# A change to a kernel

A Trainium2 kernel in Tile. Each change is traced through the code before it is run; then its result is given, and at the end why.

## The inputs

From the reference program:

~~~python
D_MODEL = 1024
BATCH = 1
SEQ = 1024
DEPTH = 1
MIX_WIDTH = D_MODEL
ATT_WIDTH = MIX_WIDTH // 2
GMLP_WIDTH = MIX_WIDTH - ATT_WIDTH
ATT_HEAD_DIM = 64
N_ATT_HEADS = ATT_WIDTH // ATT_HEAD_DIM
N_GMLP_GROUPS = 8
GMLP_GROUP_DIM = GMLP_WIDTH // N_GMLP_GROUPS
CHUNK = 128
Q_BLOCK = 128
D_FF = 2816
CONV_WIDTH = 3
EPS = 1e-6
Q_END = ATT_WIDTH
K_END = 2 * ATT_WIDTH
V_END = 3 * ATT_WIDTH
U_END = V_END + GMLP_WIDTH
G_END = U_END + GMLP_WIDTH
IN_COLS = G_END + N_ATT_HEADS
kernel_name = "fox_gmlp_convffn_hybrid"
_drawn_inputs = setup_inputs
def setup_inputs(seed: int = 0) -> dict:
    key = jax.random.key(seed)
    ks = jax.random.split(key, 16)
    f32 = jnp.float32
    x = jax.random.normal(ks[0], (BATCH, SEQ, D_MODEL), f32)
    norm_mix_g = 1.0 + 0.02 * jax.random.normal(ks[1], (DEPTH, D_MODEL), f32)
    w_in = jax.random.normal(ks[2], (DEPTH, D_MODEL, IN_COLS), f32) * D_MODEL ** -0.5
    b_forget = 2.0 + 0.5 * jax.random.normal(ks[3], (DEPTH, N_ATT_HEADS), f32)
    gmlp_norm_g = 1.0 + 0.02 * jax.random.normal(ks[4], (DEPTH, GMLP_WIDTH), f32)
    w_spatial = jax.random.normal(ks[5], (DEPTH, N_GMLP_GROUPS, CHUNK, CHUNK), f32) * CHUNK ** -0.5
    b_spatial = 1.0 + 0.1 * jax.random.normal(ks[6], (DEPTH, N_GMLP_GROUPS, CHUNK), f32)
    w_out = jax.random.normal(ks[7], (DEPTH, MIX_WIDTH, D_MODEL), f32) * MIX_WIDTH ** -0.5
    norm_ffn_g = 1.0 + 0.02 * jax.random.normal(ks[8], (DEPTH, D_MODEL), f32)
    w_up = jax.random.normal(ks[9], (DEPTH, D_MODEL, 2 * D_FF), f32) * D_MODEL ** -0.5
    conv_w = jax.random.normal(ks[10], (DEPTH, CONV_WIDTH, 2 * D_FF), f32) * CONV_WIDTH ** -0.5
    conv_b = 0.01 * jax.random.normal(ks[11], (DEPTH, 2 * D_FF), f32)
    w_down = jax.random.normal(ks[12], (DEPTH, D_FF, D_MODEL), f32) * D_FF ** -0.5
    norm_final_g = 1.0 + 0.02 * jax.random.normal(ks[13], (D_MODEL,), f32)
    return {"x": x, "norm_mix_g": norm_mix_g, "w_in": w_in, "b_forget": b_forget,
            "gmlp_norm_g": gmlp_norm_g, "w_spatial": w_spatial, "b_spatial": b_spatial,
            "w_out": w_out, "norm_ffn_g": norm_ffn_g, "w_up": w_up, "conv_w": conv_w,
            "conv_b": conv_b, "w_down": w_down, "norm_final_g": norm_final_g}
def setup_inputs(seed=0):
    import zlib
    import numpy as np
    out = dict(_drawn_inputs(seed))
    spreads = {}
    factors = {'norm_mix_g': 3.543,
     'gmlp_norm_g': 8.0,
     'norm_ffn_g': 4.552,
     'conv_b': 22.153,
     'norm_final_g': 7.537}
    for name, (base, spread) in spreads.items():
        noise = np.random.default_rng([zlib.crc32(name.encode()), seed]).standard_normal(out[name].shape)
        drawn = base * np.exp(spread * noise) if base else spread * noise
        out[name] = __import__('jax').numpy.asarray(drawn.astype(out[name].dtype))
    for name, factor in factors.items():
        out[name] = (out[name] * factor).astype(out[name].dtype)
    return out
~~~

## The kernel

This version passes the check below. Parts that the changes do not touch are left out, as marked.

~~~python
from contextlib import ExitStack
import concourse.bass as bass
import concourse.tile as tile
from concourse import mybir
from concourse.masks import make_identity
from concourse._compat import with_exitstack
F32 = mybir.dt.float32
F32R = mybir.dt.float32r
BF16 = mybir.dt.bfloat16
AF = mybir.ActivationFunctionType
ALU = mybir.AluOpType
AX = mybir.AxisListType
P = 128
EPS = 1e-6
BIG = 3.0e38
NFF = 22
WARM = 11
FILLS = {(-1, j): 1 for j in (5, 3, 2)} | {(h, s): 1 for h in range(6) for s in ((0, 2, 4) if h == 0 else (1, 4))}
FCFG = ("b", 4, 4)
C_G1, C_BS, C_CW = 0, 8, 16
C_CB = C_CW + 44 * 3
C_N = C_CB + 44
class Line:
    def __init__(self, eng, tc):
        self.eng, self.tc, self.on, self.last = eng, tc, False, None
# ... lines 26 to 31 left out
            def behind(*args, **kw):
                r = f(*args, **kw)
                after(self.tc, r, floor)
                return r
            return behind
        def call(*args, **kw):
            r = f(*args, **kw)
            if self.last is not None:
                after(self.tc, r, self.last)
            self.last = r
            return r
        return call
def after(tc, later, earlier):
    tc.add_manual_dep(later.ins, earlier.ins.name, mybir.DependencyInfo(
        mybir.DependencyClass.NoSync, mybir.DependencyReason.DATA), reason="order")
@with_exitstack
def block_kernel(ctx: ExitStack, tc: tile.TileContext, xT, xtok, wuv, wv0, wv1, wqk, cpk, bfv,
# ... lines 49 to 51 left out
    cst = ctx.enter_context(tc.tile_pool(name="cst", bufs=1))
    sml = ctx.enter_context(tc.tile_pool(name="sml", bufs=4))
    early = tc.alloc_tile_pool(name="early", bufs=1)
    raws = tc.alloc_tile_pool(name="raws", bufs=1, side="right")
    late = tc.alloc_tile_pool(name="late", bufs=1, side="right")
    drm = ctx.enter_context(tc.tile_pool(name="drm", bufs=1, space=bass.MemoryType.DRAM))
    FILL = FILLS
    FTAG, FB, BB = FCFG
    psa = tc.alloc_tile_pool(name="psa", bufs=4, space=bass.MemoryType.PSUM)
    uid = [0]
    def nm(s):
        uid[0] += 1
        return f"{s}_{uid[0]}"
    BUFS = {"x1": 2, "x2": 2, "t3": 1, "t2": 1, "t01": 1, "V": 4, "H": 4, "wy": 2, "gg": 2,
            "pt": 3, "G": 4, "A": 2, "whl": 4, "raw": 4}
    LATE = ("A", "G", "whl", "pt")
    def sb(tag, shape, dt=F32):
        return (raws if tag == "raw" else late if tag in LATE else early).tile(shape, dt, tag=tag, bufs=BUFS[tag], name=nm(tag))
    def bank():
        return psa.tile([P, 512], F32, tag="b", bufs=BB, name=nm("pb"))
    def fbank():
        return psa.tile([P, 512], F32, tag=FTAG, bufs=FB, name=nm("pf"))
    def sbank():
        return psa.tile([P, 512], F32, tag="s", name=nm("ps"))
    def f32(ap):
        return ap.bitcast(F32)
    cp = cst.tile([P, C_N], F32, name="cp")
    g1 = cst.tile([P, 8], F32, name="g1")
    act.dma_start(out=g1, in_=cpk[:, C_G1:C_G1 + 8])
    bs = cp[:, C_BS:C_BS + 8]
    eps = cst.tile([P, 1], F32, name="eps")
    one = cst.tile([P, 1], F32, name="one")
    lim = cst.tile([P, 1], F32, name="lim")
    dve.memset(eps, EPS)
    warm = sb("gg", [P, 512], BF16)
    dve.memset(warm, 0.0)
    act.activation(lim, eps, AF.Copy)
    wps = sbank()
    for _ in range(WARM):
# ... lines 91 to 93 left out
    ident = cst.tile([P, P], F32, name="ident")
    make_identity(nc, ident)
    maskb = cst.tile([P, P], BF16, name="maskb")
    pool.memset(maskb, 0.0)
    pool.affine_select(out=maskb, in_=maskb, pattern=[[-1, P]], compare_op=ALU.is_ge,
                       fill=BIG, base=0, channel_multiplier=1)
    pad = cst.tile([P, 17], F32, name="pad")
    dve.memset(pad, 0.0)
    zf = cst.tile([P, 8, 17], F32, name="zf")
    rstd1 = cst.tile([P, 8], F32, name="rstd1")
    ss1 = cst.tile([P, 8], F32, name="ss1")
    qd = drm.tile([8, 2, 64, 1024], F32, name="qd")
    kd = drm.tile([8, 2, 64, 1024], F32, name="kd")
    rbd = drm.tile([8, P], F32, name="rbd")
    ncr = drm.tile([8, 1024], F32, name="ncr")
    ncd = drm.tile([2, 8, 1024], F32, name="ncd")
    oned = drm.tile([2, 1024], F32, name="oned")
    vd = drm.tile([2, P, 4, 256], F32, name="vd")
    hpd = drm.tile([8, P, 1024], F32, name="hpd")
    h2d = drm.tile([8, P, 1024], F32, name="h2d")
    hx = drm.tile([NFF // 2, 8, P, 512], F32, name="hx")
    rsd = drm.tile([8, 8, P], F32, name="rsd")
    def split_w(src, hl, hi_eng="act", lo_eng="dve"):
        h, l = hl
        if hi_eng == "act":
            act.copy(h, src)
        elif hi_eng == "pool":
            pool.tensor_copy(h, src)
        else:
            dve.tensor_copy(h, src)
        eng = dve if lo_eng == "dve" else pool
        return eng.tensor_tensor(out=l, in0=src, in1=f32(h), op=ALU.subtract)
    gates = {}
    def behind(inst, key):
        if key in gates:
            after(tc, inst, gates[key])
    def xset(tags):
        return [sb(t, [P, 2, 2, 512], F32R) for t in tags]
    RAW = {n: [sb(t, [P, 2, 512]) for t in tags] for n, tags in (
        ("x21", ("V", "V")), ("x11", ("H", "H")), ("x22", ("x1", "x2")), ("x12", ("t3", "t2")))}
    XS = {n: xset(tags) for n, tags in (("B11", ("V", "V")), ("T2", ("H", "H")), ("B21", ("x1", "x2")))}
    def xs(n, hl, k):
        return XS[n][k // 2][:, hl, k % 2, :]
    def x2(n, hl, j):
        return XS[n][j][:, hl, :, :]
    def gk(k):
        return g1[:, k:k + 1]
    def xr(n, k):
        return RAW[n][k // 2][:, k % 2, :]
    def load_x(n, k, row, hf):
        sp.dma_start(out=xr(n, k), in_=xT[row * P:(row + 1) * P, hf * 512:hf * 512 + 512])
    lo, hi = slice(0, 512), slice(512, 1024)
    RTAG = ("wy", "wy", "whl", "whl", "whl", "whl")
    rn = [0]
    def ring(dt=F32R, n=512):
        rn[0] += 1
        return sb(RTAG[(rn[0] - 1) % 6], [P, 2, n], dt)
    def psq(tag):
        return psa.tile([P, 512], F32, tag="s" if tag in "ab" else "b", bufs=4, name=nm("q" + tag))
    def own(n, src, k, row):
        act.activation(xs(n, 0, k), src, AF.Copy, scale=gk(row))
        dve.scalar_tensor_tensor(out=xs(n, 1, k), in0=src, scalar=gk(row), in1=f32(xs(n, 0, k)),
                                 op0=ALU.mult, op1=ALU.subtract)
    def hl_of(n, j, src):
        act.copy(x2(n, 0, j), src)
        dve.tensor_tensor(out=x2(n, 1, j), in0=src, in1=f32(x2(n, 0, j)), op=ALU.subtract)
    tj = sb("G", [P, 2, 2, 512])
    tmp = [[sb("pt", [P, 2, 512]) for _ in range(3)], [sb("t01", [P, 2, 512]), tj[:, 0], tj[:, 1]]]
    ua = [sb("raw", [P, 2, 512]) for _ in range(4)]
    gb = []
    for k in range(4):
        load_x("x11", k, k, 0)
        sp.dma_start(out=ua[k][:, 0, :], in_=wuv[k, :, 0, :])
    sp.dma_start(out=cp, in_=cpk)
    for k in range(4):
        load_x("x21", k, 4 + k, 0)
        sp.dma_start(out=ua[k][:, 1, :], in_=wuv[k, :, 1, :])
    for k in range(4):
        load_x("x12", k, k, 1)
    for k in range(4):
        load_x("x22", k, 4 + k, 1)
    wl = sb("A", [P, 3, 2, 264])
    for k in range(3):
        sp.dma_start(out=wl[:, k], in_=wv0[k])
    wl3 = [sb("gg", [P, 264]) for _ in range(2)]
    for i in range(2):
        sp.dma_start(out=wl3[i], in_=wv0[3, :, i, :])
    for p_ in range(2):
        t = sb("G", [P, 2, 2, 512])
        for j in range(2):
            sp.dma_start(out=t[:, j], in_=wuv[2 * p_ + j, :, 2:4, :])
            gb.append(t[:, j])
    vgt = [sb("G", [P, 4, 512]) for _ in range(2)]
    ut = [sb("A", [P, 4, 512]) for _ in range(2)]
    def tsplit(src, gate=None, n=512, tag=None):
        w = sb(tag, [P, 2, n], F32R) if tag else ring(n=n)
        d = split_w(src, (w[:, 0], w[:, 1]))
        if gate:
            behind(d, gate)
        return w
    def tmul(banks, w, n, k, first, apart=False, ms_=range(4), own=True):
        ops = [(m, c) for m in ms_ for c in range(3)]
        for m, c in sorted(ops, key=lambda o: (o[1] > 0, o)) if apart else ops:
            ms = slice(m * P, (m + 1) * P)
            xi, wi = ((0, 0), (0, 1), (1, 0))[c]
            pe.matmul(banks[m], xs(n, xi, k)[:, ms], w[:, wi, :], start=(first and k == 0 and c == 0 and (own or m % 2 == 0)),
                      stop=(k == 3 and c == 2), skip_group_check=True)
    def tprod(banks, src, n, first):
        for k in range(4):
            tmul(banks, tsplit(src(k)), n, k, first)
    def gelu(t, tt):
        act.activation(t, t, AF.Gelu_apprx_tanh, scale=rstd1[:, tt:tt + 1])
    B = [bank() for _ in range(4)]
    S = [sbank() for _ in range(4)]
    act.on = dve.on = True
    for k in range(4):
        own("B11", xr("x11", k), k, k)
        tmul(B, tsplit(ua[k][:, 0, :]), "B11", k, True, apart=(k == 0))
    for k in range(4):
        own("B21", xr("x21", k), k, 4 + k)
        tmul(S, tsplit(ua[k][:, 1, :]), "B21", k, True)
    for m in range(4):
        act.copy(vgt[0][:, m, :], B[m])
    for j in range(2):
        dve.tensor_tensor(out=tmp[j][0], in0=RAW["x11"][j], in1=RAW["x12"][j], op=ALU.subtract)
    def half(banks):
        return [b[:, 0:264] for b in banks]
    def values_low(k):
        for i, n in ((0, "B11"), (1, "B21")):
            tmul(half(B), tsplit(wl[:, k, i, :] if k < 3 else wl3[i], n=264), n, k, i == 0)
    def keep(banks, hf):
        t = ring(F32).rearrange("p a (b c) -> p (a b) c", c=256)
        for m in range(4):
            act.copy(t[:, m, :], banks[m][:, 0:256])
            act.copy(zf[:, 4 * hf + m, 0:8], banks[m][:, 256:264])
        sp.dma_start(out=vd[hf], in_=t)
    def t2_of(j):
        t1, t2, t3 = tmp[j]
        for c in range(2):
            k = 2 * j + c
            act.activation(t3[:, c], xr("x22", k), AF.Copy, scale=gk(4 + k))
            dve.scalar_tensor_tensor(out=t2[:, c], in0=t1[:, c], scalar=gk(k), in1=t3[:, c],
                                     op0=ALU.mult, op1=ALU.add)
    values_low(0)
    t2_of(0)
    values_low(1)
    t2_of(1)
    hl_of("T2", 0, tmp[0][1])
    hl_of("T2", 1, tmp[1][1])
    values_low(2)
    for m in range(4):
        dve.tensor_tensor(out=ut[0][:, m, :], in0=S[m], in1=vgt[0][:, m, :], op=ALU.add)
    values_low(3)
    xq = sb("A", [P, 2, 1024])
    def squares(*tts):
        for tt in tts:
            t = xq[:, tt % 2, :]
            sp.dma_start(out=t, in_=xtok[tt * P:(tt + 1) * P, :])
            act.activation(t, t, AF.Square, accum_out=ss1[:, tt:tt + 1])
    s2 = []
    def sum23(k):
        a11, a21, a22 = ua[k][:, 0, :], gb[k][:, 0, :], gb[k][:, 1, :]
        s2.append(sb("gg", [P, 512]))
        dve.tensor_tensor(out=a11, in0=a21, in1=a11, op=ALU.add)
        dve.tensor_tensor(out=s2[k], in0=a11, in1=a22, op=ALU.add)
    def sum4(k):
        a12 = ua[k][:, 1, :]
        dve.tensor_tensor(out=a12, in0=s2[k], in1=a12, op=ALU.add)
    sum23(0)
    sum23(1)
    squares(0)
    tmul(S, tsplit(s2[0]), "T2", 0, True)
    tmul(S, tsplit(s2[1]), "T2", 1, True)
    squares(1, 2)
    for k in (2, 3):
        sum4(k - 2)
        sum23(k)
    for k in (2, 3):
        tmul(S, tsplit(s2[k]), "T2", k, True)
        squares(*((3,) if k == 2 else ()))
    keep(B, 0)
    squares(4)
    B, S = S, B
    for k in range(4):
        dve.scalar_tensor_tensor(out=xr("x12", k), in0=xr("x12", k), scalar=gk(k), in1=tmp[k // 2][2][:, k % 2],
                                 op0=ALU.mult, op1=ALU.subtract)
    XS["T3"] = xset(("x1", "x2"))
    for j in range(2):
        hl_of("T3", j, RAW["x12"][j])
        for k in (2 * j, 2 * j + 1):
            tmul(S, tsplit(ua[k][:, 0, :]), "T3", k, True)
        if j == 0:
            squares(5)
    for w in gb:
        dve.tensor_tensor(out=w[:, 0, :], in0=w[:, 0, :], in1=w[:, 1, :], op=ALU.add)
    XS["T1"] = xset(("H", "H"))
    for k in range(4):
        if k == 3:
            for m in range(4):
                dve.tensor_tensor(out=ut[1][:, m, :], in0=B[m], in1=vgt[0][:, m, :], op=ALU.subtract)
        own("T1", tmp[k // 2][0][:, k % 2], k, k)
        if k in (1, 2):
            squares(5 + k)
    for k in range(4):
        tmul(B, tsplit(gb[k][:, 0, :]), "T1", k, True)
    act.on = dve.on = False
    act.activation(rstd1, ss1, AF.Sqrt, bias=eps[:, 0:1], scale=1.0 / 1024)
    dve.reciprocal(rstd1, rstd1)
    rb = sb("t01", [P, 1024])
    act.dma_start(out=rbd.rearrange("a p -> p a"), in_=rstd1)
    sp.dma_start(out=rb, in_=rbd.rearrange("a b -> (a b)").unsqueeze(0).to_broadcast((P, 1024)))
    for m in range(4):
        gelu(ut[0][:, m, :], m)
    for m in range(4):
        dve.tensor_tensor(out=vgt[1][:, m, :], in0=ut[1][:, m, :], in1=S[m], op=ALU.add)
    for j in range(2):
        t2 = tmp[j][1]
        for c in range(2):
            k = 2 * j + c
            dve.scalar_tensor_tensor(out=t2[:, c], in0=xr("x21", k), scalar=gk(4 + k), in1=t2[:, c],
                                     op0=ALU.mult, op1=ALU.subtract)
    XS["T4"] = xset(("V", "V"))
    for j in range(2):
        hl_of("T4", j, tmp[j][1])
    tprod(S, lambda k: gb[k][:, 1, :], "T4", False)
    XS["B22"] = xset(("t3", "t2"))
    for j in range(2):
        hl_of("B22", j, tmp[j][2])
    sum4(2)
    sum4(3)
    wh = []
    for ks in (range(3), (3,)):
        t = sb("G", [P, len(ks), 2, 264])
        for j, k in enumerate(ks):
            sp.dma_start(out=t[:, j], in_=wv0[k])
            wh.append(t[:, j])
    for m in range(4):
        dve.tensor_tensor(out=vgt[1][:, m, :], in0=vgt[1][:, m, :], in1=B[m], op=ALU.subtract)
    tprod(B, lambda k: ua[k][:, 1, :], "B22", False)
    for m in range(4):
        gelu(vgt[1][:, m, :], 4 + m)
        dve.tensor_tensor(out=vgt[0][:, m, :], in0=ut[1][:, m, :], in1=S[m], op=ALU.add)
        gelu(vgt[0][:, m, :], m)
    def product(ps, w, n, first):
        c = 0
        for k in range(4):
            ks = slice(k * P, (k + 1) * P)
            for wi, xi in ((0, 0), (0, 1), (1, 0)):
                pe.matmul(ps, w[:, wi, ks], xs(n, xi, k), start=(first and c == 0), stop=(c == 11),
                          skip_group_check=True)
                c += 1
    class Weights:
        def __init__(self, i):
            self.a, self.b = sb("raw", [P, 2, 512]), sb("raw", [P, 2, 512])
            sp.dma_start(out=self.a, in_=wqk[i, :, 2:4, :])
            sp.dma_start(out=self.b, in_=wqk[i, :, 0:2, :])
            self.w = {}
            self.src = {"A11": self.a[:, 0, :], "A12": self.a[:, 1, :], "A22": self.b[:, 1, :]}
        def split(self, *names):
            for n in names:
                self.w[n] = tsplit(self.src[n])
        def sums(self):
            a11, a21, a22 = self.a[:, 0, :], self.b[:, 0, :], self.b[:, 1, :]
            s2_ = sb("gg", [P, 512])
            pool.tensor_tensor(out=a11, in0=a21, in1=a11, op=ALU.add)
            pool.tensor_tensor(out=s2_, in0=a11, in1=a22, op=ALU.add)
            pool.tensor_tensor(out=a21, in0=a21, in1=a22, op=ALU.add)
            self.src.update({"S3": a11, "S2": s2_, "S1": a21})
        def last_sum(self):
            a12 = self.a[:, 1, :]
            pool.tensor_tensor(out=a12, in0=self.src["S2"], in1=a12, op=ALU.add)
            self.src["S4"] = a12
    gms = cst.tile([P, 64], F32, name="gms")
    def gate_part(hf, t):
        sq = sb("pt", [P, 2, 512])
        act.activation(sq, vgt[hf][:, t:t + 2, :], AF.Square)
        r = gms[:, hf * 32 + t * 8:hf * 32 + t * 8 + 16]
        dve.tensor_reduce(out=r, in_=sq.rearrange("p t (g d) -> p (t g) d", d=64), axis=AX.X, op=ALU.add)
    def gate_norm():
        act.activation(gms, gms, AF.Sqrt, bias=eps[:, 0:1], scale=1.0 / 64)
        dve.reciprocal(gms, gms)
        for hf in (1, 0):
            for t in (0, 2):
                v3 = vgt[hf][:, t:t + 2, :].rearrange("p t (g d) -> p (t g) d", d=64)
                r = gms[:, hf * 32 + t * 8:hf * 32 + t * 8 + 16]
                dve.tensor_tensor(out=v3, in0=v3, in1=r.unsqueeze(2).to_broadcast((P, 16, 64)), op=ALU.mult)
    gate_part(1, 0)
    gate_part(1, 2)
    S = [bank() for _ in range(4)]
    def values_high(k):
        t = wh[k]
        pool.tensor_tensor(out=t[:, 1, :], in0=t[:, 0, :], in1=t[:, 1, :], op=ALU.add)
        tmul(half(S), tsplit(t[:, 0, :], n=264), "T3", k, True)
        tmul(half(S), tsplit(t[:, 1, :], n=264), "B22", k, False)
    values_high(0)
    values_high(1)
    W = [Weights(0)]
    W[0].split("A11")
    values_high(2)
    W[0].split("A12")
    W[0].sums()
    W[0].last_sum()
    values_high(3)
    keep(S, 1)
    for m in range(4):
        dve.tensor_tensor(out=ut[1][:, m, :], in0=B[m], in1=ut[1][:, m, :], op=ALU.subtract)
        gelu(ut[1][:, m, :], 4 + m)
    gate_part(0, 0)
    gate_part(0, 2)
    gate_norm()
    xu = {}
    def q1(i, tag):
        qa = psq(tag)
        xu[i] = sb("pt", [P, 2, 512])
        product(qa, W[i].w["A11"], "B11", True)
        act.copy(xu[i][:, 0, :], qa)
        return qa
    qa = q1(0, "a")
    q2 = psq("a")
    product(q2, W[0].w["A12"], "B21", True)
    def forget():
        c = sb("gg", [P, 512])
        r = sb("gg", [P, 512], F32R)
        bfb = c[:, 136:144]
        tri, ones = r[:, 0:P], r[:, P:2 * P]
        sp.dma_start(out=bfb, in_=bfv.to_broadcast((P, 8)))
        one128 = one[:, 0:1].to_broadcast((P, P))
        act.copy(ones, one128)
        sp.dma_start(out=oned.rearrange("s (t p) -> (s t) p", p=P), in_=f32(ones[0:16, :]))
        dve.scalar_tensor_tensor(out=tri, in0=maskb, scalar=0.0, in1=ident, op0=ALU.is_gt, op1=ALU.add)
        return c, r
    def forget_sums(c, r):
        bfb, z, e = c[:, 136:144], c[:, 144:208], c[:, 208:272]
        tri, ones, lh, ll = r[:, 0:P], r[:, P:2 * P], r[:, 256:320], r[:, 320:384]
        v3 = lambda t: t.rearrange("p (h t) -> p h t", h=8)
        dve.tensor_tensor(out=v3(z), in0=zf[:, :, 0:8].rearrange("p t h -> p h t"),
                          in1=rstd1.unsqueeze(1).to_broadcast((P, 8, 8)), op=ALU.mult)
        dve.tensor_tensor(out=v3(z), in0=v3(z), in1=bfb.unsqueeze(2).to_broadcast((P, 8, 8)), op=ALU.add)
        dve.scalar_tensor_tensor(out=e, in0=z, scalar=-1.0, in1=z, op0=ALU.mult, op1=ALU.max)
        act.activation(e, e, AF.Exp, scale=-1.0)
        x = act.activation(e, e, AF.Ln, bias=one[:, 0:1])
        after(tc, act.activation(pad[:, 0:1], eps, AF.Exp), x)
        dve.tensor_scalar(out=z, in0=z, scalar1=-1.0, scalar2=0.0, op0=ALU.mult, op1=ALU.max)
        dve.tensor_tensor(out=z, in0=z, in1=e, op=ALU.add)
        dve.tensor_copy(lh, z)
        dve.tensor_tensor(out=ll, in0=z, in1=f32(lh), op=ALU.subtract)
        yield
        ps = bank()
        for o, m in ((64, tri), (128, ones)):
            pe.matmul(ps[:, o:o + 64], m, lh, start=True, stop=False)
            pe.matmul(ps[:, o:o + 64], m, ll, start=False, stop=True)
        whole, run = v3(ps[:, 128:192]), v3(e)
        dve.memset(run[:, :, 0:1], 0.0)
        for tt in range(1, 8):
            dve.tensor_tensor(out=run[:, :, tt:tt + 1], in0=run[:, :, tt - 1:tt], in1=whole[:, :, tt - 1:tt], op=ALU.add)
        dve.tensor_tensor(out=v3(z), in0=v3(ps[:, 64:128]), in1=run, op=ALU.add)
        yield
        pe.transpose(ps[0:64, 192:320], z, ident)
        rows = c[0:64, 272:400]
        act.activation(rows, ps[0:64, 192:320], AF.Copy, scale=-1.0)
        sp.dma_start(out=ncr.rearrange("h (t p) -> (h t) p", p=P), in_=rows)
        yield
    fg = forget()
    tq, tk = sb("G", [P, 2, 1024]), sb("G", [P, 2, 1024])
    def emit(t, dst, i, scale, parts):
        for o in parts:
            dve.scalar_tensor_tensor(out=t[:, 1, o], in0=t[:, 1, o], scalar=scale, in1=rb[:, o],
                                     op0=ALU.mult, op1=ALU.mult)
            act.copy(t[:, 0, o].bitcast(F32R), t[:, 1, o])
            dve.tensor_tensor(out=t[:, 1, o], in0=t[:, 1, o], in1=t[:, 0, o], op=ALU.subtract)
            for j in range(2):
                sp.dma_start(out=dst[2 * i + j].rearrange("s d t -> d s t")[:, :, o], in_=t[j * 64:(j + 1) * 64, :, o])
    def nxt_of(i):
        if i == 3:
            while True:
                yield None
        w = Weights(i + 1)
        W.append(w)
        yield None
        w.split("A11")
        yield q1(i + 1, "a")
        w.sums()
        w.split("S2", "S3", "A12")
        w.last_sum()
        yield None
        yield None
    def qk_step(i, qa, nxt):
        w, t = W[i], xu[i]
        x1, u2 = t[:, 0, :], t[:, 1, :]
        qb = psq("b")
        product(qb, w.w["S2"], "T2", True)
        next(nxt)
        dve.tensor_tensor(out=u2, in0=qb, in1=x1, op=ALU.subtract)
        qc = psq("c")
        product(qc, w.w["S3"], "T3", True)
        dve.tensor_tensor(out=tk[:, 1, hi], in0=u2, in1=qc, op=ALU.add)
        w.split("S1")
        if i > 0:
            product(qa, w.w["A12"], "B21", False)
            act.copy(tq[:, 1, lo], qa)
        else:
            dve.tensor_tensor(out=tq[:, 1, lo], in0=q2, in1=x1, op=ALU.add)
        emit(tq, qd, i, -0.125, (lo,))
        w.split("A22")
        qd_ = psq("d")
        product(qd_, w.w["S1"], "T1", True)
        d = dve.tensor_tensor(out=tk[:, 1, hi], in0=tk[:, 1, hi], in1=qd_, op=ALU.subtract)
        if i == 3:
            gates["keys"] = d
        if i == 0:
            next(fsum)
        elif i == 2:
            gate_gain(1)
        product(qc, w.w["A22"], "T4", False)
        dve.tensor_tensor(out=tk[:, 1, lo], in0=u2, in1=qc, op=ALU.add)
        if i < 3:
            emit(tk, kd, i, 1.0, (lo, hi))
        qa = next(nxt)
        w.split("S4")
        next(nxt)
        product(qd_, w.w["S4"], "B22", False)
        if i == 0:
            next(fsum)
        d = dve.tensor_tensor(out=tq[:, 1, hi], in0=qd_, in1=u2, op=ALU.subtract)
        if i == 3:
            gates["queries"] = d
            emit(tk, kd, i, 1.0, (lo, hi))
        emit(tq, qd, i, -0.125, (hi,))
        return qa
    gg = []
    def gate_gain(hf):
        if not gg:
            gg.append(sb("gg", [P, 512]))
            sp.dma_start(out=gg[0], in_=ggain.to_broadcast((P, 512)))
        for t in (0, 2):
            v = vgt[hf][:, t:t + 2, :]
            behind(dve.tensor_tensor(out=v, in0=v, in1=gg[0].unsqueeze(1).to_broadcast((P, 2, 512)), op=ALU.mult), "queries")
    W[0].split("S2", "S3")
    fsum = forget_sums(*fg)
# ... lines 533 to 536 left out
    for k in range(4):
        t = sb("raw", [P, 2, 256])
        sp.dma_start(out=t, in_=wv1[k])
        wvr.append(t)
    w0 = [tsplit(wvr[k].rearrange("p a b -> p (a b)"), "keys" if k < 2 else "queries", tag="whl") for k in range(4)]
    gate_gain(0)
    vgs = [sb("H", [P, 2, 2, 8, 64], F32R) for _ in range(4)]
    def gate_split(hf):
        for c in range(4):
            src = vgt[hf][:, :, c * P:(c + 1) * P].rearrange("p t (g d) -> p g t d", g=2)
            h = vgs[c][:, 0, :, hf * 4:hf * 4 + 4, :]
            l = vgs[c][:, 1, :, hf * 4:hf * 4 + 4, :]
            act.copy(h, src)
            x = dve.tensor_tensor(out=l, in0=src, in1=f32(h), op=ALU.subtract)
            if hf and c > 1:
                behind(x, "keys")
# ... lines 553 to 555 left out
    V = []
    def evac_v(tt, hf, ps):
        v = V[tt // 2][:, tt % 2, 4 * hf:4 * hf + 4]
        p3 = ps.rearrange("p (h d) -> p h d", h=4)
        x = act.activation(v[:, :, 0, :], p3, AF.Copy, scale=rstd1[:, tt:tt + 1])
        def low():
            dve.scalar_tensor_tensor(out=v[:, :, 1, :], in0=p3, scalar=rstd1[:, tt:tt + 1],
                                     in1=f32(v[:, :, 0, :]), op0=ALU.mult, op1=ALU.subtract)
            return x
        return low
    def kept(hf):
        t = sb("G" if hf else "wy", [P, 4, 256])
        sp.dma_start(out=t, in_=vd[hf])
        for j in range(4):
            if j % 2 == 0:
                V.append(sb("V", [P, 2, 8, 2, 64], F32R))
            x = evac_v(4 * hf + j, 0, t[:, j, :])()
        return x
# ... lines 574 to 576 left out
    def seq(m):
        if order:
            after(tc, m, order[0])
        order[:] = [m]
    queued = []
    def sg_load(hf):
        wrs = []
        for kp in range(2):
            wr = sb("raw", [P, 2, 512])
            queued[:] = [sp.dma_start(out=wr, in_=wos[hf, kp])]
            after(tc, queued[0], loads[0])
            wrs += [wr[:, 0, :], wr[:, 1, :]]
        return wrs
    splits = []
    def sg_split(wr, hi="act"):
        w = sb("whl", [P, 2, 512], F32R)
        splits[:] = [split_w(wr, (w[:, 0], w[:, 1]), hi, "pool")]
        return w
    def spatial_weights():
        wr = sb("pt", [P, 8, P])
        sp.dma_start(out=wr, in_=wsp)
        pool.affine_select(out=wr, in_=wr, pattern=[[0, 8], [1, P]], compare_op=ALU.is_ge,
                           fill=0.0, base=0, channel_multiplier=-1)
        ws = [sb("wy", [P, 8, P], F32R) for _ in range(2)]
        split_w(wr, ws)
        return ws
    def spatial():
        act.on = dve.on = True
        for m in range(3):
            evac_v(4 + m, 1, VH[m])()
        vlow = evac_v(7, 1, VH[3])
        tmp = [sb("pt", [P, 4, 256]) for _ in range(2)]
        for g in range(8):
            c, j = g // 2, g % 2
# ... lines 611 to 613 left out
            m = pe.matmul(ps, ws[1][:, g, :], vgs[c][:, 0, j], start=False, stop=True)
            v3 = lambda t: t.rearrange("p (t d) -> p t d", d=64)
            u = [ut[hf][:, :, g * 64:(g + 1) * 64] for hf in range(2)]
            dve.scalar_tensor_tensor(out=u[0], in0=v3(ps[:, 0:256]), scalar=bs[:, g:g + 1], in1=u[0],
                                     op0=ALU.add, op1=ALU.mult)
            t = tmp[g // 4][:, g % 4, :]
            def second():
                act.activation(t, ps[:, 256:512], AF.Identity, bias=bs[:, g:g + 1])
                x = pool.tensor_tensor(out=u[1], in0=v3(t), in1=u[1], op=ALU.mult)
                after(tc, x, splits[0])
            if g < 7:
# ... lines 625 to 629 left out
    def turn_sg(hf, c, ps):
        if hf == 0:
            sgT[c] = sb("G", [P, 2, 1024], F32R)
        for t in range(4):
            seq(pe.transpose(ps[:, t * P:(t + 1) * P], ut[hf][:, t, c * P:(c + 1) * P], ident))
        return ps
    def sg_o(hf):
        return slice(hf * 512, hf * 512 + 512)
    def sg_hi(hf, c, ps):
        act.copy(sgT[c][:, 0, sg_o(hf)], ps)
    def sg_lo(hf, c, ps):
        dve.tensor_tensor(out=sgT[c][:, 1, sg_o(hf)], in0=ps, in1=f32(sgT[c][:, 0, sg_o(hf)]), op=ALU.subtract)
    idr = sb("t01", [P, 1024])
# ... lines 643 to 649 left out
    S = [sbank() for _ in range(4)]
    def vbank(tt):
        return S[tt // 2][:, tt % 2 * 256:tt % 2 * 256 + 256]
    VH, VL = [vbank(4 + m) for m in range(4)], [vbank(m) for m in range(4)]
    a1 = [w0[k][:, :, 0:256] for k in range(4)]
    for k in range(4):
        tmul(VH, a1[k], "T3", k, True, own=False)
    for k in range(4):
        tmul(VL, a1[k], "B11", k, True, own=False)
    for k in range(4):
        pool.tensor_tensor(out=wvr[k][:, 1, :], in0=wvr[k][:, 0, :], in1=wvr[k][:, 1, :], op=ALU.add)
# ... lines 661 to 663 left out
    def head_loads(h):
# ... lines 665 to 676 left out
        rows[h] = sml.tile([P, 8], F32, tag="rs", name=nm("rs"))
    head_loads(0)
    for k in range(4):
        tmul(VL, w0[k][:, :, 256:512], "B21", k, False)
    kept(1)
    ws = spatial_weights()
    for m in range(4):
        evac_v(m, 1, VL[m])()
    a12 = [tsplit(wvr[k][:, 1, :], n=256, tag="whl") for k in range(4)]
    for k in range(2):
        tmul(VH, a12[k], "B22", k, False)
    for m in range(4):
        for k in (2, 3):
            tmul(VH, a12[k], "B22", k, False, ms_=(m,))
    whs, wrs = [], sg_load(0)
    for s in range(2):
        after(tc, sp.dma_start(out=ncd[s].rearrange("h (t p) -> (h t) p", p=P), in_=sums[1 + s]), queued[0])
# ... lines 694 to 708 left out
    TTAG = [("gg", "gg"), ("wy", "wy"), ("t2", "H"), ("t3", "H")]
    exs = []
    def row_tail(h):
        p, hh, rs = h // 2, h % 2, rows[h]
        ptr = bank()
        rt = idr[0:8, 640 + P * hh:640 + P * (hh + 1)]
        seq(pe.transpose(ptr[0:8, 0:P], rs, ident))
        act.copy(rt, ptr[0:8, 0:P])
        act.dma_start(out=rsd[h], in_=rt)
        sp.dma_start(out=attF[p][hh * 64:hh * 64 + 64, 1, :],
                     in_=rsd[h].rearrange("a b -> (a b)").unsqueeze(0).to_broadcast((64, 1024)))
    def pair_half(p, o):
        if attT[p] is None:
            attT[p] = sb("A" if p < 2 else "G", [P, 2, 1024], F32R)
        f, t = attF[p], attT[p]
        if p < 3:
            pool.tensor_tensor(out=f[:, 0, o], in0=f[:, 0, o], in1=f[:, 1, o], op=ALU.mult)
            pool.tensor_copy(t[:, 0, o], f[:, 0, o])
            pool.tensor_tensor(out=t[:, 1, o], in0=f[:, 0, o], in1=f32(t[:, 0, o]), op=ALU.subtract)
        else:
            dve.tensor_tensor(out=f[:, 0, o], in0=f[:, 0, o], in1=f[:, 1, o], op=ALU.mult)
            act.copy(t[:, 0, o], f[:, 0, o])
            dve.tensor_tensor(out=t[:, 1, o], in0=f[:, 0, o], in1=f32(t[:, 0, o]), op=ALU.subtract)
    psa.release()
    psa = tc.alloc_tile_pool(name="psb", bufs=4, space=bass.MemoryType.PSUM, reuse_waits="tile")
    def place():
        return psa.tile([P, 1024], F32, tag="L", bufs=2, name=nm("pl"))
# ... lines 736 to 738 left out
    def logits_mm(h, j, ps):
        A, B, A2, B2 = abs_[h][:, 0, :], abs_[h][:, 1, :], a2s[0:66, h % 2, :], b2s[0:66, h % 2, :]
        n = (j + 1) * P
        qs = slice(j * P, (j + 1) * P)
        for c in range(0, n, 512):
            e = min(n, c + 512)
            seq(pe.matmul(ps[:, c:e], A[:, qs], B[:, c:e], start=True, stop=False))
            seq(pe.matmul(ps[:, c:e], A2[:, qs], B2[:, c:e], start=False, stop=True))
        return ps
    def logits_min(h, j, ps):
# ... lines 749 to 754 left out
        mn = sml.tile([P, 1], F32, tag="mn", name=nm("mn"))
        m = dve.tensor_tensor_reduce(out=places[h, i][jj], in0=ps[:, 0:n], in1=msk[:, 1024 - n:1024], scale=1.0,
                                     scalar=lim[:, 0:1], op0=ALU.add, op1=ALU.min, accum_out=mn)
        if h and j == 6:
# ... lines 759 to 762 left out
    def logits_exp(h, j, mn):
        t = places[h, j // 2][j % 2]
        exs.append(act.activation(t, t, AF.Exp, bias=mn, scale=-1.0, accum_out=rows[h][:, j:j + 1]))
        return exs[-1]
    def logits(h, j):
        logits_exp(h, j, logits_min(h, j, logits_mm(h, j, place())))
# ... lines 769 to 802 left out
                attF[p] = sb("H", [P, 2, 1024])
# ... lines 804 to 814 left out
                hs = sb("raw", [P, 512])
# ... lines 816 to 831 left out
            wr = sb("raw", [P, 1024])
# ... lines 833 to 836 left out
                t = sb("G", [P, 2, 1024], F32R)
# ... lines 838 to 843 left out
    STEPS = [[(h, i, 2 * c) for i in (3, 2, 1, 0) for c in range(i + 1)] for h in range(8)]
    STEPS = [s[n:n + 2] for s in STEPS for n in range(0, 10, 2)]
    NEXT = (((7,), ()), ((6,), ()), ((5,), (4,)), ((3,), (2,)), ((1,), (0,)))
    def fill(key):
        for _ in range(FILL.get(key, 0)):
            next(filler, None)
# ... lines 850 to 865 left out
    act.on = dve.on = False
# ... lines 867 to 873 left out
    for n, step in enumerate(STEPS):
# ... lines 875 to 894 left out
            attF[h // 2] = sb("H", [P, 2, 1024])
        if s == (1 if h < 7 else 2):
            recips[h] = dve.reciprocal(rows[h], rows[h])
        out_copy = None
        for c, (g, pt, js) in enumerate(zip(step, now, NEXT[s])):
# ... lines 900 to 910 left out
    for o in (slice(512, 1024), slice(0, 512)):
        pair_half(3, o)
    after(tc, act.activation(pad[:, 0:1], eps, AF.Sqrt), last_copy)
    ss2 = cst.tile([P, 8], F32, name="ss2")
    early.release()
    psa.release()
    psa = tc.alloc_tile_pool(name="psc", bufs=4, space=bass.MemoryType.PSUM, reuse_waits="tile")
    upl = tc.alloc_tile_pool(name="upl", bufs=1, reuse_waits="tile")
    xtp = tc.alloc_tile_pool(name="xtp", bufs=1, reuse_waits="tile")
    g2b = xtp.tile([P, 1024], F32, name="g2b")
    sp.dma_start(out=g2b, in_=g2r.to_broadcast((P, 1024)))
    XB = {}
    def xb_tile(pool_, n):
        XB[n] = pool_.tile([P, 2, 4, 512], F32R, tag="x" + n, bufs=1, name="x" + n)
    for n in ("B11", "B21", "T2", "T3"):
        xb_tile(upl, n)
    def ut_(pool_, tag, shape, dt, bufs):
        return pool_.tile(shape, dt, tag=tag, bufs=bufs, name=nm(tag))
    xt = {n: xtp.tile([P, 4, 512], F32, tag="xt" + n, name="xt" + n) for n in ("B11", "B21", "B22")}
    AHEAD = 2
    split_of = {}
    def upw_a(i):
        wr = sb("raw", [P, 2, 512])
# ... lines 934 to 937 left out
        def split(names):
            for n in names:
                t = ut_(upl, "wha", [P, 2, 512], F32R, 4)
                split_of[n] = split_w(wr[:, ("A11", "A12").index(n), :], (t[:, 0], t[:, 1]))
                behind(split_of[n], "sums" if i < AHEAD else "hg")
                out[n] = t
            return out
# ... lines 945 to 947 left out
        wr = sb("raw", [P, 2, 512])
# ... lines 949 to 962 left out
        def split(names):
            for n in names:
                t = ut_(upr, "whb", [P, 2, 512], F32R, 6)
                behind(split_w(src[n], (t[:, 0], t[:, 1])), "sums")
                out[n] = t
            return out
# ... lines 969 to 972 left out
    def wmm(tt, hf, ps, ks_):
        ts_ = slice(tt * P, (tt + 1) * P)
        for k in ks_:
            w = wo[k][hf]
            pe.matmul(ps, attT[k][:, 0, ts_], w[:, 0, :], start=(k == 0), stop=False)
            pe.matmul(ps, attT[k][:, 0, ts_], w[:, 1, :], start=False, stop=False)
            pe.matmul(ps, attT[k][:, 1, ts_], w[:, 0, :], start=False, stop=(k == 3))
    def hload(tt):
        h2[tt] = sb("pt", [P, 1024])
        sp.dma_start(out=h2[tt], in_=hpd[tt])
    def hadd(tt, hf, ps):
        o = slice(hf * 512, hf * 512 + 512)
        x = dve.tensor_tensor(out=h2[tt][:, o], in0=ps, in1=h2[tt][:, o], op=ALU.add)
        if tt == 5:
            after(tc, x, normed[1])
    def norm2(tt):
        xn[tt] = ut_(xtp, "xn", [P, 1024], F32, 2)
        r = ss2[:, tt:tt + 1]
        act.activation(xn[tt], h2[tt], AF.Square, accum_out=r)
        act.activation(r, r, AF.Sqrt, bias=eps[:, 0:1], scale=1.0 / 1024)
        dve.reciprocal(r, r)
        normed[tt] = dve.scalar_tensor_tensor(out=xn[tt], in0=h2[tt], scalar=r, in1=g2b, op0=ALU.mult, op1=ALU.mult)
        sp.dma_start(out=h2d[tt], in_=h2[tt])
    def lo_of(n, c, src):
        dve.tensor_tensor(out=XB[n][:, 1, :, c], in0=src, in1=f32(XB[n][:, 0, :, c]), op=ALU.subtract)
    def hl_of(n, c, src):
        act.copy(XB[n][:, 0, :, c], src)
        lo_of(n, c, src)
    def flip(tt):
# ... lines 1002 to 1009 left out
        if tt < 4:
            for n, p3 in (("B11", pp[0]), ("B21", pp[1])):
                hl_of(n, c, p3)
            for n, p3 in (("B11", pp[0]), ("B21", pp[1])):
                act.copy(xt[n][:, :, c], p3)
            return
        b11, b21, b22 = (xt[n][:, :, c] for n in ("B11", "B21", "B22"))
        t3 = ut_(xtp, "t3", [P, 4, P], F32, 1)
        t2 = ut_(xtp, "t2", [P, 4, P], F32, 1)
        act.copy(b22, pp[1])
        dve.tensor_tensor(out=b11, in0=b11, in1=pp[0], op=ALU.subtract)
        dve.tensor_tensor(out=t3, in0=b22, in1=pp[0], op=ALU.subtract)
        d = dve.tensor_tensor(out=t2, in0=b22, in1=b11, op=ALU.add)
        hl_of("T2", c, t2)
        hl_of("T3", c, t3)
        dve.tensor_tensor(out=b21, in0=t2, in1=b21, op=ALU.subtract)
        return d
    WA = [upw_a(i) for i in range(AHEAD)]
    W = [WA[0][1](("A11", "A12"))]
# ... lines 1029 to 1034 left out
    WB = [upw_b(0, W[0], True), upw_b(1, W[1], True)]
# ... lines 1036 to 1051 left out
    upr = tc.alloc_tile_pool(name="upr", bufs=1, side="right", reuse_waits="tile")
    for n in ("T1", "T4", "B22"):
        xb_tile(upr, n)
    def product(ps, w, xb, first, last):
        n = 0
        for k in range(4):
            ks = slice(k * P, (k + 1) * P)
            for wi, xi in ((0, 0), (0, 1), (1, 0)):
                pe.matmul(ps, w[:, wi, ks], xb[:, xi, k, :], start=(first and n == 0), stop=(n == 11),
                          skip_group_check=True)
                n += 1
    def psq(tag):
        return psa.tile([P, 512], F32, tag="b" if tag in "ab" else "s", bufs=4, name=nm("q" + tag))
# ... lines 1065 to 1074 left out
    def late_sum(n, src):
        for j in range(2):
            k = slice(2 * j, 2 * j + 2)
            act.copy(XB[n][:, 0, k, :], xt[src][:, k, :])
            dve.tensor_tensor(out=XB[n][:, 1, k, :], in0=xt[src][:, k, :], in1=f32(XB[n][:, 0, k, :]), op=ALU.subtract)
    late_sum("T1", "B11")
    WB[0](("S1",))
    late_sum("T4", "B21")
    late_sum("B22", "B22")
    HID = [None] * NFF
    def up_a(i, w):
        qa = psq("a")
        x1 = ut_(pst_[0], "u", [P, 512], F32, 5)
        ha = ut_(pst_[0], "h", [P, 1024], F32, 3)
        product(qa, w["A11"], XB["B11"], True, True)
        act.copy(x1, qa)
        return qa, x1, ha
    def up_a2(i, w, st):
        qa, x1, ha = st
        product(qa, w["A12"], XB["B21"], False, True)
        act.copy(ha[:, 0:512], qa)
    def conv(h, c, ch):
        w = [cp[:, C_CW + ch * 3 + t:C_CW + ch * 3 + t + 1] for t in range(3)]
        act.activation(c, h, AF.Identity, bias=cp[:, C_CB + ch:C_CB + ch + 1], scale=w[2])
        dve.scalar_tensor_tensor(out=c[:, 1:1024], in0=h[:, 0:1023], scalar=w[1], in1=c[:, 1:1024],
                                 op0=ALU.mult, op1=ALU.add)
        dve.scalar_tensor_tensor(out=c[:, 2:1024], in0=h[:, 0:1022], scalar=w[0], in1=c[:, 2:1024],
                                 op0=ALU.mult, op1=ALU.add)
    LATE = 2
    pend = []
# ... lines 1105 to 1117 left out
            def last(m):
                after(tc, dve.tensor_tensor(out=o0, in0=e0, in1=o0, op=ALU.add), m)
                sp.dma_start(out=hx[p_, 6], in_=o0)
# ... lines 1121 to 1123 left out
    def pair_sums(p_, e, o):
        def sums(d):
            s = [ut_(pst_[0], "hs", [P, 512], F32, 3) for _ in range(4)]
            m = dve.tensor_tensor(out=s[0], in0=e[:, 512:1024], in1=o[:, 512:1024], op=ALU.add)
            if d is not None:
                after(tc, m, d)
            dve.tensor_tensor(out=s[1], in0=s[0], in1=e[:, 0:512], op=ALU.add)
            dve.tensor_tensor(out=s[2], in0=e[:, 0:512], in1=e[:, 512:1024], op=ALU.add)
            dve.tensor_tensor(out=s[3], in0=s[1], in1=o[:, 0:512], op=ALU.add)
            for j in range(4):
                sp.dma_start(out=hx[p_, 3 + j], in_=s[j])
        pend.append(sums)
    def up_b(i, w, st, early_a2, nxt, fin):
# ... lines 1137 to 1151 left out
        qd_ = psq("d")
        product(qd_, w["S1"], XB["T1"], True, True)
        hg = ut_(pp, "h", [P, 1024], F32, 3)
        dm = dve.tensor_tensor(out=hg[:, 512:1024], in0=u3, in1=qd_, op=ALU.subtract)
        if i == 1:
            gates["hg"], mult = dm, fin()
        product(qc, w["A22"], XB["T4"], False, True)
        d = dve.tensor_tensor(out=hg[:, 0:512], in0=u2, in1=qc, op=ALU.subtract)
        if i >= 5:
# ... lines 1161 to 1166 left out
        if ahead_:
            product(qd_, w["S4"], XB["B22"], False, True)
        st = next(nxt)
        if i == 1:
            after(tc, mult, split_of["A11"])
        cg = ut_(pp, "cg", [P, 1024], F32, 1)
        conv(hg, cg, NFF + i)
        next(nxt)
        act.activation(cg, cg, AF.Silu)
        if not ahead_:
            product(qd_, w["S4"], XB["B22"], False, True)
        dve.tensor_tensor(out=ha[:, 512:1024], in0=qd_, in1=u2, op=ALU.subtract)
        next(nxt)
        def fin():
            ca = ut_(pp, "ca", [P, 1024], F32, 3)
            conv(ha, ca, i)
            m = dve.tensor_tensor(out=ca, in0=ca, in1=cg, op=ALU.mult)
            HID[i] = ca
            if tail:
# ... lines 1186 to 1203 left out
    pst_ = [tc.alloc_tile_pool(name="pst", bufs=1, reuse_waits="tile")]
    def waited(i):
        x1 = ut_(pst_[0], "u", [P, 512], F32, 5)
        ha = ut_(pst_[0], "h", [P, 1024], F32, 3)
        act.copy(x1, ahead[2 * i])
        dve.tensor_tensor(out=ha[:, 0:512], in0=ahead[2 * i + 1], in1=x1, op=ALU.add)
        return None, x1, ha
    st = waited(0)
    WB[0](("A22", "S4"))
    def nxt_of(i):
# ... lines 1214 to 1216 left out
        if i + 1 < AHEAD:
            w, wb = W[i + 1], WB[i + 1]
            wa = lambda names: None
        else:
            w, wa = upw_a(i + 1)
# ... lines 1222 to 1240 left out
    dn = tc.alloc_tile_pool(name="dn", bufs=1, reuse_waits="tile")
    NP = NFF // 2
    gfb = dn.tile([P, 1024], F32, name="gfb")
    ssf = dn.tile([P, 8, 2], F32, name="ssf")
    banks = [psa.tile([P, 512], F32, tag="b" if j < 4 else "s", bufs=4, name="k%d" % j) for j in range(8)]
    RING = {"xr": (upl, "sg", 4), "xh": (upl, "wha", 4), "wh": (upr, "whb", 6)}
    def dt_(tag, shape, dt):
        p_, t, n = RING[tag]
        return ut_(p_, t, shape, dt, n)
    wd, big = [], []
    for p_, n in ((upl, "B11"), (upl, "T2"), (upl, "B21"), (upl, "T3"), (upr, "T1"), (upr, "T4"), (upr, "B22")):
        t = ut_(p_, "x" + n, [P, 2, 4, 512], F32, 1)
        for j in range(2):
            (wd if len(wd) < NP else big).append(t[:, j])
    y = [None] * 8
    XI = {"A11": 0, "A12": 1, "A22": 2, "S1": 3, "S2": 4, "S3": 5, "S4": 6}
    def wload(p_, b):
        sp.dma_start(out=wd[p_][:, b, :], in_=wdn[(2 * p_ + b // 2) * P:(2 * p_ + b // 2 + 1) * P, (b % 2) * 512:(b % 2) * 512 + 512])
    def dprod(xn_, wsrc, bk, first, wb=None, tail=1):
        def prep(p_):
            xr = dt_("xr", [P, 512], F32)
            sp.dma_start(out=xr, in_=hx[p_, XI[xn_]])
            if wb is not None:
                wload(p_, wb)
            xh = dt_("xh", [P, 2, 512], F32R)
            split_w(xr, (xh[:, 0], xh[:, 1]))
            src = wsrc(p_)
            wh = dt_("wh", [P, 2, 512], F32R)
            split_w(src, (wh[:, 0], wh[:, 1]))
            return xh, wh
        def step(m, p_, xh, wh):
            ms = slice(m * P, (m + 1) * P)
            for n, (xi, wi) in enumerate(((0, 0), (0, 1), (1, 0))):
                pe.matmul(banks[bk + m], xh[:, xi, ms], wh[:, wi, :], start=(first and p_ == 0 and n == 0),
                          stop=(p_ == NP - 1 and n == 2), skip_group_check=True)
# ... lines 1276 to 1283 left out
    def blk(b):
        return lambda p_: wd[p_][:, b, :]
    def t1(p_):
        d = wd[p_]
        dve.tensor_tensor(out=d[:, 0, :], in0=d[:, 0, :], in1=d[:, 1, :], op=ALU.subtract)
        return d[:, 0, :]
    def t2(p_):
        d = wd[p_]
        dve.tensor_tensor(out=d[:, 0, :], in0=d[:, 3, :], in1=d[:, 0, :], op=ALU.add)
        return d[:, 0, :]
    def t3(p_):
        d = wd[p_]
        dve.tensor_tensor(out=d[:, 1, :], in0=d[:, 3, :], in1=d[:, 1, :], op=ALU.subtract)
        return d[:, 1, :]
    def t4(p_):
        d = wd[p_]
        dve.tensor_tensor(out=d[:, 2, :], in0=d[:, 0, :], in1=d[:, 2, :], op=ALU.subtract)
        return d[:, 2, :]
# ... lines 1302 to 1308 left out
    for tt in range(8):
        y[tt] = dn.tile([P, 1024], F32, name="y%d" % tt)
# ... lines 1311 to 1320 left out
    for m in range(4):
        dve.tensor_tensor(out=x3[m], in0=x3[m], in1=banks[4 + m], op=ALU.subtract)
        dve.tensor_tensor(out=y[m][:, hi], in0=banks[4 + m], in1=y[m][:, hi], op=ALU.add)
        dve.tensor_tensor(out=y[4 + m][:, hi], in0=y[4 + m][:, hi], in1=x3[m], op=ALU.add)
    dprod("S2", t2, 0, True)
    def finish(tt, done):
        j = 0 if done is lo else 1
        b, r = ssf[:, tt, j:j + 1], ssf[:, tt, 1 - j:2 - j]
        act.activation(r, r, AF.Sqrt, bias=b, scale=1.0 / 1024)
        dve.reciprocal(r, r)
        todo = lo if done is hi else hi
        if tt != 6:
            act.activation(y[tt][:, done], y[tt][:, done], AF.Copy, scale=r)
        dve.scalar_tensor_tensor(out=y[tt][:, todo], in0=y[tt][:, todo], scalar=r, in1=gfb[:, todo],
                                 op0=ALU.mult, op1=ALU.mult)
        if tt == 6:
            dve.tensor_scalar(out=y[tt][:, done], in0=y[tt][:, done], scalar1=r, scalar2=None, op0=ALU.mult)
        sp.dma_start(out=out[tt * P:(tt + 1) * P, :], in_=y[tt])
    def gain(tt, half):
        dve.tensor_tensor(out=y[tt][:, half], in0=y[tt][:, half], in1=gfb[:, half], op=ALU.mult)
        b = ssf[:, tt, 0 if half is lo else 1:1 if half is lo else 2]
        dve.tensor_scalar(out=b, in0=b, scalar1=1.0 / 1024, scalar2=EPS, op0=ALU.mult, op1=ALU.add)
    for m in range(4):
        dve.tensor_tensor(out=u2[m], in0=banks[m], in1=x1[m], op=ALU.subtract)
# ... lines 1345 to 1348 left out
        dve.tensor_tensor(out=y[4 + m][:, lo], in0=y[4 + m][:, lo], in1=u2[m], op=ALU.add)
    dprod("S3", t3, 4, True)
    for m in range(4):
        dve.tensor_tensor(out=u2[m], in0=u2[m], in1=banks[4 + m], op=ALU.subtract)
# ... lines 1353 to 1365 left out
def layouts(inp):
# ... lines 1367 to 1377 left out
    cb = g["conv_b"][0].reshape(44, P).T
    col = lambda v: v.reshape(8, P).T
    cpk = np.concatenate([col(g["norm_mix_g"][0]), g["b_spatial"][0].T, cw, cb], axis=1)
    w_out = g["w_out"][0]
# ... lines 1382 to 1389 left out
def kernel(**inputs):
# ... lines 1391 to 1395 left out
    args = {n: nc.dram_tensor(n, a.shape, mybir.dt.from_np(a.dtype), kind="ExternalInput").ap()
            for n, a in arrays.items()}
    args["out"] = nc.dram_tensor("out", (1024, 1024), F32, kind="ExternalOutput").ap()
# ... lines 1399 to 1403 left out
~~~

## The check

Each version is built for the chip and then run in the instruction-level simulator with its race detector on. The run must end, and the outputs must be finite and agree with the reference within bounds. A version can fail by a data race, a semaphore race, a deadlock, NaN or inf, wrong values, a read of memory that it has not written, or a refusal by the build. The simulator fills memory that was never written with NaN and refuses most reads of bytes that still belong to an earlier tile. Tile gives a tile its slot at its first write; tiles of one tag take their slots in the order in which the code first writes them, while other ready work may be reordered; a deadlock over slots is found when the kernel is built.

## Change 1, to the kernel above

~~~diff
--- before.py
+++ after.py
@@ -286,7 +286,7 @@
             squares(5)
     for w in gb:
         dve.tensor_tensor(out=w[:, 0, :], in0=w[:, 0, :], in1=w[:, 1, :], op=ALU.add)
-    XS["T1"] = xset(("H", "H"))
+    XS["T1"], mid = xset(("H", "H")), sb("H", [P, 4, 512])
     for k in range(4):
         if k == 3:
             for m in range(4):
@@ -296,26 +296,25 @@
             squares(5 + k)
     for k in range(4):
         tmul(B, tsplit(gb[k][:, 0, :]), "T1", k, True)
+        if k == 1:
+            act.activation(rstd1, ss1, AF.Sqrt, bias=eps[:, 0:1], scale=1.0 / 1024)
+            dve.reciprocal(rstd1, rstd1)
+    for m in range(4):
+        gelu(ut[0][:, m, :], m)
+    for k in range(4):
+        t2 = tmp[k // 2][1][:, k % 2]
+        dve.scalar_tensor_tensor(out=t2, in0=xr("x21", k), scalar=gk(4 + k), in1=t2, op0=ALU.mult, op1=ALU.subtract)
+    for m in range(4):
+        dve.tensor_tensor(out=mid[:, m, :], in0=ut[1][:, m, :], in1=S[m], op=ALU.add)
+    XS["T4"] = xset(("V", "V"))
+    for j in range(2):
+        hl_of("T4", j, tmp[j][1])
+        for k in (2 * j, 2 * j + 1):
+            tmul(S, tsplit(gb[k][:, 1, :]), "T4", k, False)
     act.on = dve.on = False
-    act.activation(rstd1, ss1, AF.Sqrt, bias=eps[:, 0:1], scale=1.0 / 1024)
-    dve.reciprocal(rstd1, rstd1)
     rb = sb("t01", [P, 1024])
     act.dma_start(out=rbd.rearrange("a p -> p a"), in_=rstd1)
     sp.dma_start(out=rb, in_=rbd.rearrange("a b -> (a b)").unsqueeze(0).to_broadcast((P, 1024)))
-    for m in range(4):
-        gelu(ut[0][:, m, :], m)
-    for m in range(4):
-        dve.tensor_tensor(out=vgt[1][:, m, :], in0=ut[1][:, m, :], in1=S[m], op=ALU.add)
-    for j in range(2):
-        t2 = tmp[j][1]
-        for c in range(2):
-            k = 2 * j + c
-            dve.scalar_tensor_tensor(out=t2[:, c], in0=xr("x21", k), scalar=gk(4 + k), in1=t2[:, c],
-                                     op0=ALU.mult, op1=ALU.subtract)
-    XS["T4"] = xset(("V", "V"))
-    for j in range(2):
-        hl_of("T4", j, tmp[j][1])
-    tprod(S, lambda k: gb[k][:, 1, :], "T4", False)
     XS["B22"] = xset(("t3", "t2"))
     for j in range(2):
         hl_of("B22", j, tmp[j][2])
@@ -328,7 +327,7 @@
             sp.dma_start(out=t[:, j], in_=wv0[k])
             wh.append(t[:, j])
     for m in range(4):
-        dve.tensor_tensor(out=vgt[1][:, m, :], in0=vgt[1][:, m, :], in1=B[m], op=ALU.subtract)
+        dve.tensor_tensor(out=vgt[1][:, m, :], in0=mid[:, m, :], in1=B[m], op=ALU.subtract)
     tprod(B, lambda k: ua[k][:, 1, :], "B22", False)
     for m in range(4):
         gelu(vgt[1][:, m, :], 4 + m)
~~~

### Trace

1. The diff, hunk by hunk.
   - Hunk 1: `mid = sb("H", [P, 4, 512])` joins the T1 allocation. The tag is H in pool `early`, at 4·512·4 = 8192 bytes per partition.
   - Hunk 2a: `rstd1` is computed inside the T1 product loop, after k = 1, with `act.on` and `dve.on` still True.
   - Hunk 2b: the gelus of `ut[0]`, the T4 operand (`tmp[..][1]`), the sum with `S[m]`, `hl_of("T4")` and the T4 product move before `act.on = dve.on = False`. The sum now writes `mid` instead of `vgt[1]`. The T4 splits are interleaved per j.
   - Hunk 2c: the `rb` loads follow the T4 product in the text.
   - Hunk 3: `vgt[1]` is first written from `mid` minus `B[m]`.

2. `rstd1`: does every column of `ss1` exist before the Sqrt? `squares(0)`, `(1, 2)`, `(3,)`, `(4)`, `(5)`, and `squares(5 + k)` for k = 1, 2 giving 6 and 7, all stand before the T1 product loop. Eight columns are written. The Sqrt reads all eight, the reciprocal follows, and `gelu(ut[0][:, m, :], m)` comes after both. This move is sound.

3. T4 operand: `tmp[k // 2][1][:, k % 2]` for k = 0, 1, 2, 3 gives tmp[0][1] columns 0 and 1, then tmp[1][1] columns 0 and 1. The old loop covered the same four. T2's splits read those tiles earlier in the text, so the overwrite is an ordinary tracked write after read. `xr("x21", k)` is `RAW["x21"]` under tag V, whose slots T4 takes afterwards. Its last read is the line just above `XS["T4"]`, as before.

4. PSUM: after `B, S = S, B`, the name S holds four banks of tag b, with the T3 product in them. `mid[:, m, :] = ut[1] + S[m]` reads them, and then the T4 matmuls with first False add into them. `pe.matmul(banks[m], ...)` therefore has a write-after-read on the `mid` add of each m. The T4 matmuls cannot run until the `mid` adds have run.

5. Tag H: which slot does `mid` get? `BUFS` has `"H": 4`, and the diff leaves it alone. First writes with tag H, in code order:
   - tile 1 and tile 2: `RAW["x11"]`, written by `load_x("x11", ...)`.
   - tile 3 and tile 4: `XS["T2"]`, written by `hl_of("T2", 0, ...)` and `hl_of("T2", 1, ...)`.
   - tile 5 and tile 6: `XS["T1"]`, written by `own("T1", ...)` at k = 0 and k = 2.
   - tile 7: `mid`, written by the dve add at m = 0.

   All four slots are full after tile 4. Tiles 5 and 6 need two releases, and tile 7 needs a third.

6. Who is released? `RAW["x11"]` is last read by `own("B11", ...)` and by `tmp[j][0] = x11 - x12`, both before T1 is written. Its two slots go to T1. The slots still held are then T1 (two) and T2 (two).

7. Is T2 dead by now? The S-block product `tmul(S, tsplit(s2[k]), "T2", k, True)` is past, but `XS["T2"]` is not reassigned in any printed line. `qk_step` holds `product(qb, w.w["S2"], "T2", True)` for i = 0..3, and `product` reads `xs(n, xi, k)` out of `XS[n]`. Both T2 tiles stay live until the last of those. T1 is likewise read by `product(qd_, w.w["S1"], "T1", True)`. The first slot that `mid` can have comes free only after a `qk_step` product.

8. Could that be a mere delay? It is a delay only if the `qk_step` products can run without `mid`. Their outputs come from `psq`: `tag="s" if tag in "ab" else "b"`. `qb` has "b", hence tag s; `qc` and `qd_` have tag b. The tag b banks are held by S of step 4. The next takers of tag b are `S = [bank() for _ in range(4)]`, first written by `values_high(0)`. They need the old S banks released, and the last reader is `vgt[0][:, m, :] = ut[1] + S[m]`, which reads the T4 result. That result needs the T4 matmuls, and these need the `mid` adds by step 4. Since `qb` is tag s, the route through it is still to be shown.

9. Tag s: the name B holds the four sbanks with the T1 product. Their chain is `vgt[1] = mid - B[m]`, then the B22 product adding into B, then `ut[1] = B[m] - ut[1]`. `q1(0, "a")`, `q2` and `qb` need tag s slots, so they need B released. The first of these readers takes `mid` as an input, and the B22 matmuls write B after it reads. No bank of B can be released until `mid` has been written, so `qb` cannot start either.

10. The cycle closes. The `mid` add at m = 0 waits for a T2 tile's release; that waits for the T2 product into `qb`; that waits for a B bank; that waits for `vgt[1] = mid - B[m]`; that waits for the `mid` add. A second cycle runs through the b banks and `values_high`. Reordering of ready work does not help, since every link is a data or slot dependency.

11. Could another H slot be free? Later H tiles are `vgs` (four) and `attF`, all first written after the projections, which fits H being exactly full of T1 and T2 until then. Each tag has its own slots, so free space elsewhere in `early` does not serve. Size does not matter either: an H slot is already 2·2·512·4 = 8192 bytes, so the pool does not grow and no space refusal arises.

12. Remaining places. `hl_of("T4", j, ...)` interleaved with the splits uses the `ring` tags in the same rotation of four requests. Operands of the `mid` add are one PSUM and one SBUF input with an SBUF output on VectorE, which is legal; the Trainium skill's page "PSUM — Partial Sum Buffer" allows at most one tensor input from PSUM. Hunk 3 now reads only SBUF `mid` and PSUM B, also legal. The `rb` tile of tag t01 still follows the T4 work that reads tmp[1]; its old holder is not reused by anything new.

13. Weighing. The arithmetic of the reordered block agrees with the old one. The fault is `mid` as a fifth simultaneously live tile on a four-slot tag whose holders are freed only by work that depends on `mid`. It holds on every schedule, and it is met when slots are assigned at build, before any value or race could matter. The omitted lines would have to alter `BUFS` or rebind `XS["T2"]` to change this, and the printed `qk_step` speaks against it. The forecast is a deadlock over slots.

Verdict before the run: it deadlocks (chance of passing: 3 in 100).

### Result

The version deadlocked.

~~~text
DeadlockException: Deadlock detected!
Tile raw_107_973 (needed by I-975, InstDMACopy from kernel.py::347) is waiting for a slot of tag 'raw' of pool 'raws' (bufs=4); all of that tag's slots are held by raw_22_144, raw_23_145, raw_24_146, raw_25_147.
Tile G_91_818 (needed by I-819, InstDMACopy from kernel.py::327) is waiting for a slot of tag 'G' of pool 'late' (bufs=4); all of that tag's slots are held by G_17_139, G_29_181, G_30_184, G_31_187.
Tile H_77_650 (needed by I-737, InstTensorTensor from kernel.py::38) is waiting for a slot of tag 'H' of pool 'early' (bufs=4); all of that tag's slots are held by H_13_135, H_14_136, H_75_648, H_76_649.
Tile t01_196_1743 (needed by I-1744, InstMemset from kernel.py::643) is waiting for a slot of tag 't01' of pool 'early' (bufs=1); all of that tag's slots are held by t01_88_807.
If the tiles on a line above must be live at the same time, raise bufs= for their tag or give some of them another tag.
  line 1398, in kernel: with tile.TileContext(nc) as tc:
~~~

## Trying a fix

Steps 5 to 10 found this: H_77_650 is `mid`, with all four H slots held by T2 (H_13_135, H_14_136) and T1 (H_75_648, H_76_649). `mid` needs a slot idle at this point. Tag t3 is idle between `hl_of("T3", 0, ...)` and `hl_of("B22", 0, ...)`; t2 would block the B22 split that frees `tj`.

~~~diff
--- before.py
+++ after.py
@@ -287,5 +287,5 @@
     for w in gb:
         dve.tensor_tensor(out=w[:, 0, :], in0=w[:, 0, :], in1=w[:, 1, :], op=ALU.add)
-    XS["T1"], mid = xset(("H", "H")), sb("H", [P, 4, 512])
+    XS["T1"], mid = xset(("H", "H")), sb("t3", [P, 4, 512])
     for k in range(4):
         if k == 3:
~~~

`mid` takes the t3 slot after `RAW["x12"][0]` was last read for T3. Its 8192 bytes equal B22's, so no pool grows. The first B22 tile now waits for the four `mid - B[m]` reads. Those need a G slot for `vgt[1]`, third after the two `wh` tiles; `tj` gives it once the second B22 tile, in t2, is split. That split must run ahead of the first, which the unchained section allows. The left-out lines of `Line` are the main risk. Chance of passing: 87 in 100.

The patched version passed the check.

The run confirms that `mid` fits the t3 slot and that the unmoved B22 calls can be reordered enough; it did not try t2 and, like all of these runs, was not on a chip. The patch cures the fault. It gives up one overlap: the first B22 tile now waits for the reads of `mid`. Moving `hl_of("B22", 0, ...)` below those reads would state that order in the code.

## Why change 1 failed

The rule that decides the case is that a tile needs a free slot of its tag at its first write, and the release of that slot must not depend, directly or through other work, on that write. The message and the checker's terms give it. Before the change the sum went into `vgt[1]`, tag G, in a section where `act.on` and `dve.on` were False, so T4 splits could run ahead and free a `gb` tile.

On a chip. The build stops while the instructions are being ordered, so no program exists and nothing reaches a chip.

The trace in hindsight. Steps 5 to 10 decided it, and the result bears them out.

Step 3 is false in "Its last read is the line just above `XS["T4"]`, as before": the four `mid` adds now stand between them. Step 12 is false in "The `rb` tile of tag t01 still follows the T4 work that reads tmp[1]": `rb` stood before that work until this change, and the T4 work reads `tmp[1][1]`, which lies in `tj`, tag G. The t01 tile is `tmp[1][0]`, last read by `own("T1", ...)`. Step 11's list of later H tiles is incomplete, because `TTAG` also names tag H, for tiles of the attention part that comes later still. None of these slips touches the cycle.

Step 13 left room for unseen lines to alter `BUFS` or rebind `XS["T2"]`; the result closes that. The patched version shows that the idle t3 slot was enough, with no added buffer.

To carry over. When a change adds a live tile to a tag, list the tiles holding that tag's slots at its first write, find the last reader of each, and check that at least one slot, beyond those that earlier first writes of the tag will take, comes free without waiting, through data, slots, PSUM banks or stated order, on the write of the new tile. Then check the same for the next tile that takes the new tile's slot: here t2 would have passed the first check and failed this one.
